# A change to a kernel

A Trainium2 kernel in raw Bass. Each change is traced through the code before it is run; then its result is given, and at the end why.

## The inputs

From the reference program:

~~~python
D_MODEL = 1024
BATCH = 1
SEQ = 128
DEPTH = 1
DEC_BATCH = 1
DEC_SEQ = 1024
PAST_LEN = 256
GRID_W = 64
W_A = 256
W_B = 256
W_C = 512
HEAD_C = 64
H_C = W_C // HEAD_C
D_MIX = W_A + W_B + W_C
CONV_A = 3
CONV_B = 31
LORA_W = 64
LORA_A = 64
N_DIR = 2
OFF_B = 4 * W_A
OFF_C = OFF_B + 3 * W_B
SHIFT_W = 3 * W_C + N_DIR * LORA_W + N_DIR * LORA_A
OFF_G = OFF_C + SHIFT_W
D_IN = OFF_G + W_C
RMS_EPS = 1e-6
LN_EPS = 1e-5
GN_EPS = 64e-5
kernel_name = "hybrid_conv_rwkv7_flow_step"
_drawn_inputs = setup_inputs
def setup_inputs(seed: int = 0) -> dict:
    key = jax.random.key(seed)
    ks = jax.random.split(key, 32)
    nrm = lambda i, shape, s: jax.random.normal(ks[i], shape, jnp.float32) * s
    L = DEPTH
    return {
        'x_prompt': nrm(0, (BATCH, SEQ, D_MODEL), 1.0),
        'x_sample': nrm(1, (DEC_BATCH, DEC_SEQ, D_MODEL), 1.0),
        'c': nrm(2, (DEC_BATCH, D_MODEL), 1.0),
        'state_rwkv': nrm(3, (DEC_BATCH, DEPTH, N_DIR, H_C, HEAD_C, HEAD_C), 0.3),
        'c_ctx': nrm(4, (D_MODEL,), 1.0),
        'ada_w': nrm(5, (L, D_MODEL, 3 * D_MODEL), 0.5 * D_MODEL ** -0.5),
        'ada_b': nrm(6, (L, 3 * D_MODEL), 0.02),
        'g_pre': 1.0 + nrm(7, (L, D_MODEL), 0.05),
        'g_post': 1.0 + nrm(8, (L, D_MODEL), 0.05),
        'w_in': nrm(9, (L, D_MODEL, D_IN), D_MODEL ** -0.5),
        'conv_a': nrm(10, (L, CONV_A, W_A), CONV_A ** -0.5),
        'conv_b': nrm(11, (L, CONV_B, W_B), CONV_B ** -0.5),
        'conv_b_bias': nrm(12, (L, W_B), 0.02),
        'ln_b_g': 1.0 + nrm(13, (L, W_B), 0.05),
        'ln_b_b': nrm(14, (L, W_B), 0.02),
        'mu': jax.random.uniform(ks[15], (L, SHIFT_W), jnp.float32, 0.1, 0.9),
        'w0': jax.random.uniform(ks[16], (L, N_DIR, W_C), jnp.float32, -4.0, 1.0),
        'w2': nrm(17, (L, N_DIR, LORA_W, W_C), 0.1 * LORA_W ** -0.5),
        'a0': nrm(18, (L, N_DIR, W_C), 0.5),
        'a2': nrm(19, (L, N_DIR, LORA_A, W_C), 0.1 * LORA_A ** -0.5),
        'k_k': 0.85 + nrm(20, (L, W_C), 0.05),
        'k_a': 1.0 + nrm(21, (L, W_C), 0.05),
        'r_k': nrm(22, (L, H_C, HEAD_C), 0.1),
        'gn_g': 1.0 + nrm(23, (L, W_C), 0.05),
        'gn_b': nrm(24, (L, W_C), 0.02),
        'w_out': nrm(25, (L, D_MIX, D_MODEL), D_MIX ** -0.5),
    }
def setup_inputs(seed=0):
    import zlib
    import numpy as np
    out = dict(_drawn_inputs(seed))
    spreads = {}
    factors = {'state_rwkv': 7.734,
     'g_post': 3.986,
     'conv_b_bias': 8.0,
     'ln_b_g': 8.0,
     'ln_b_b': 49.869,
     'w2': 4.072,
     'gn_g': 5.306,
     'gn_b': 24.182}
    for name, (base, spread) in spreads.items():
        noise = np.random.default_rng([zlib.crc32(name.encode()), seed]).standard_normal(out[name].shape)
        drawn = base * np.exp(spread * noise) if base else spread * noise
        out[name] = __import__('jax').numpy.asarray(drawn.astype(out[name].dtype))
    for name, factor in factors.items():
        out[name] = (out[name] * factor).astype(out[name].dtype)
    return out
~~~

## The kernel

This version passes the check below. Parts that the changes do not touch are left out, as marked.

~~~python
from contextlib import ExitStack
import concourse.bass as bass
from concourse import mybir
# ... lines 4 to 9 stand in the diff
SEQ, DEC_SEQ = 128, 1024
GRID_W = 64
ROWS = DEC_SEQ // GRID_W
TP, TS = 2, 132
W = TS + DEC_SEQ + 2
NB = 3
NC = W // NB
D_MIX = 1024
CONV_A, CONV_B = 3, 31
HEAD = 64
C = 64
PAIRS = 4
LEVELS = 6
UNROLL = 4
# ... lines 24 to 27 left out
for _name, _rows in (("c_ctx", 8), ("c", 8), ("g_pre", 8), ("conv_b_bias", 2), ("ln_b_g", 2), ("ln_b_b", 2),
                     ("mu", 14), ("w0", 8), ("a0", 8), ("k_k", 4), ("k_a", 4), ("r_k", 4), ("gn_g", 4),
                     ("gn_b", 4), ("conv_a", 6)):
    VEC_ROWS[_name] = (_n, _rows)
# ... lines 32 to 48 stand in the diff
           [(k, TS + 512 * g, 512, 1 + 4 * g, 1) for g in range(2) for k in range(KT)]
def hybrid_step_kernel(nc, x_prompt, x_sample, c, state_rwkv, c_ctx, ada_w, ada_b, g_pre, g_post, w_in,
                       conv_a, conv_b, conv_b_bias, ln_b_g, ln_b_b, mu, w0, w2, a0, a2, k_k, k_a,
                       r_k, gn_g, gn_b, w_out, y_prompt, y_sample, new_state):
    ctx = ExitStack()
# ... lines 54 to 74 stand in the diff
        smod = sb("smod", 16)
        hmu = sb("hmu", 14)
        omu = sb("omu", 14)
        shf = sb("shf", KT, 2)
        scl = sb("scl", KT, 2)
        small = sb("small", 36)
        epst = sb("epst", 4)
# ... lines 82 to 87 stand in the diff
        a2s = sb("a2s", 512)
        def carve(start=0):
            at = [start]
            def take(*shape):
                n = 1
                for s in shape:
                    n *= s
                v = arena[:, at[0]:at[0] + n]
                at[0] += n
                assert at[0] <= ARENA, at[0]
                if len(shape) == 1:
                    return v
                names = "abcd"[:len(shape)]
                return v.rearrange(f"p ({' '.join(names)}) -> p {' '.join(names)}",
                                   **{names[i]: shape[i] for i in range(len(shape))})
# ... lines 103 to 105 left out
        def col(name, i):
            return cols(name)[:, i:i + 1]
# ... lines 108 to 151 left out
        l_st = [ssem(f"state_ready_{d}") for d in DIRS]
        nums = [s.num for s in step_sems]
# ... lines 154 to 167 stand in the diff
            s = part1.enter_context(nc.semaphore(name))
            sems1.append(s.num)
            return s
        sems1 = []
        s_vec = sem1("vectors_landed")
        s_w2 = sem1("lora_landed")
        s_x = [sem1(f"x_landed_{i}") for i in range(3)]
# ... lines 175 to 180 stand in the diff
        s_const = sem1("constants_built")
        s_pool = sem1("pool_chain")
# ... lines 183 to 190 left out
        s_sc = sem1("scale_shift_ready")
        s_ss = sem1("squares_summed")
        s_ms = sem1("mean_square_ready")
        s_sd = sem1("x_deviation_ready")
# ... lines 195 to 201 stand in the diff
        s_gb = sem1("gate_b_ready")
        s_xa = sem1("xa_copied")
        s_cx = sem1("cg_times_xa_ready")
        s_bg = sem1("bg_applied")
        s_ya = sem1("ya_ready")
        s_raw = sem1("raw_copied")
        s_sum = sem1("neighbours_summed")
        s_mix = sem1("shift_mixed")
# ... lines 210 to 214 left out
        s_lv = sem1("ln_variance_summed")
        s_ls = sem1("ln_deviation_ready")
# ... lines 217 to 239 stand in the diff
            @block.sync
            def _(sp):
                def flat(a):
                    names = "abcd"[:len(a.shape)]
# ... lines 244 to 250 left out
                def spill(first, tiles, ready, count, spilled):
                    sp.wait_ge(ready, count)
                    sp.dma_start(mix_dram[first:first + 2].rearrange("m p w -> p m w"), tiles).then_inc(spilled, 16)
                for n, (kind, k) in enumerate(LOADS):
# ... lines 255 to 258 left out
                    slot = ring[:, n % RING, :]
# ... lines 260 to 264 left out
                    else:
                        at = 256 * PIECES[k][1]
                        sp.dma_start(slot.rearrange("p (k n) -> p k n", k=KT),
                                     w_in[0, :, at:at + 256].rearrange("(k p) n -> p k n", p=P)).then_inc(s_wl[n % RING], 16)
                    if n == 0:
                        for s in range(2):
                            sp.dma_start(adab[s:s + 1, :], ada_b[:, 0:2048]).then_inc(s_adab, 16)
                            sp.dma_start(grow[s:s + 1, :], ada_b[:, 2048:3072]).then_inc(s_adab, 16)
                            sp.dma_start(gpost[s:s + 1, :], g_post).then_inc(s_adab, 16)
# ... lines 274 to 285 stand in the diff
                sp.wait_ge(s_sb, 16)
            @block.gpsimd
            def _(pool):
                n_pool = [0]
                def link(ins):
                    n_pool[0] += 1
                    ins.then_inc(s_pool, 1)
                    pool.wait_ge(s_pool, n_pool[0])
                link(pool.memset(blocks, 1.0))
                for l in range(7):
                    b = 1 << l
                    m = blocks[:, l, :].rearrange("p (n b) -> p n b", b=b)
                    link(pool.affine_select(out=m, in_=m, compare_op=ALU.is_ge, fill=0.0, base=0,
                                            pattern=[[-b, P // b], [0, b]], channel_multiplier=1))
                    link(pool.affine_select(out=m, in_=m, compare_op=ALU.is_ge, fill=0.0, base=b - 1,
                                            pattern=[[b, P // b], [0, b]], channel_multiplier=-1))
# ... lines 302 to 307 left out
                for n, (sign, base) in enumerate(((1, -1), (1, 0), (-1, -1), (-1, 0))):
                    link(pool.affine_select(out=triw[:, n, :], in_=triw[:, n, :], compare_op=ALU.is_ge, fill=0.0,
                                            base=base, pattern=[[sign, P]], channel_multiplier=-sign))
                for d in range(2):
                    for half in range(2):
                        r = slice(64 * half, 64 * half + 64)
                        for slot, kind in enumerate((0, 1, 0)):
# ... lines 315 to 330 stand in the diff
                act.dma_start(xtok[:, 0, :], x_prompt[0]).then_inc(s_x[0], 16)
                act.dma_start(xtok[:, 1:5, :], xs[:, 0:4, :]).then_inc(s_x[1], 16)
                act.dma_start(xtok[:, 5:9, :], xs[:, 4:8, :]).then_inc(s_x[2], 16)
# ... lines 334 to 336 left out
                act.activation(small[:, 18:34], vec[:, 0:16], ACT.Tanh, scale=0.5).then_inc(s_tm, 1)
                for i in range(9):
                    if i in (0, 1, 5):
                        act.wait_ge(s_x[(0, 1, 5).index(i)], 16)
                    if i:
                        act.wait_ge(s_ss, i)
                    act.activation(junk, xtok[:, i, :], ACT.Square, accum_out=ss[:, i:i + 1]).then_inc(s_ss, 1)
# ... lines 344 to 396 stand in the diff
                    if MIX0 + 5 <= j <= MIX0 + 8:
                        kk_norm(j - MIX0 - 5)
                    if j == MIX0 + 13:
                        act.wait_ge(s_mix, 13)
                        act.activation(lwT, lwT, ACT.Tanh).then_inc(s_lwt, 1)
            @block.tensor
            def _(pe):
# ... lines 404 to 409 left out
                for k in range(KT):
                    pe.wait_ge(s_wl[k % RING], 16 * (k // RING + 1))
                    for b in range(4):
                        last = pe.matmul(ps[0:2, b, :], mods[:, k, :], ring[:, k % RING, 512 * b:512 * b + 512],
                                         start=(k == 0), stop=(k == KT - 1))
                    last.then_inc(s_wu, 1)
                pe.wait_ge(s_row, 1)
                for m in range(16):
                    last = pe.transpose(ps[:, 4, 2 * m:2 * m + 2], row[:, P * m:P * m + P], eye[0:2, 0:2])
# ... lines 419 to 428 stand in the diff
                    for n in range(NB):
                        cut = slice(n * NC, (n + 1) * NC)
                        if n:
                            pe.wait_ge(s_lx, n)
                        pe.matmul(ps[:, 6, 0:NC], ones[:, :], T[:, 4, cut], start=True, stop=False)
                        pe.matmul(ps[:, 6, 0:NC], ones[:, :], T[:, 5, cut], start=False, stop=True).then_inc(s_lm, 1)
                        pe.wait_ge(s_lq, n + 1)
                        if n:
# ... lines 437 to 466 stand in the diff
                            n = LOADS.index(("gate", k // 2))
                            if k % 2 == 0:
                                pe.wait_ge(s_wl[n % RING], 16 * (n // RING + 1))
                            for b in range(2):
                                at = D_MODEL * (k % 2) + 512 * b
                                last = pe.matmul(ps[0:2, 6 + b, :], mods[:, k, :], ring[:, n % RING, at:at + 512],
                                                 start=(k == 0), stop=(k == KT - 1))
                            if k % 2:
                                last.then_inc(s_gu, 1)
                    if j == MIX0:
# ... lines 477 to 482 stand in the diff
                def link(ins):
                    n_dve[0] += 1
                    ins.then_inc(s_dve, 1)
                    dve.wait_ge(s_dve, n_dve[0])
# ... lines 487 to 502 left out
                for i in range(9):
                    dve.tensor_scalar(xtok[:, i, :], xtok[:, i, :], rs[:, i:i + 1], None, ALU.mult).then_inc(s_xn, 1)
                dve.wait_ge(s_wu, KT)
                dve.wait_ge(s_adab, 96)
                dve.tensor_tensor(row, ps[0:2, 0:4, :].rearrange("p b n -> p (b n)"), adab, ALU.add).then_inc(s_row, 1)
                dve.wait_ge(s_at, 1)
                cols4 = ps[:, 4, 0:32].rearrange("p (m s) -> p m s", s=2)
                dve.tensor_copy(shf[:, :, :], cols4[:, 0:KT, :])
                dve.scalar_tensor_tensor(out=scl[:, :, :], in0=cols4[:, KT:, :], scalar=1.0,
# ... lines 512 to 522 stand in the diff
                    for t in order[first:last]:
                        w = cb[:, 2 * t + g:2 * t + g + 1]
# ... lines 525 to 528 left out
                        for at, n, step in ((TP, SEQ, 1), (TS, ROWS, GRID_W)):
# ... lines 530 to 533 left out
                            done = dve.scalar_tensor_tensor(out=o[:, a:b], in0=x[:, a + off * step:b + off * step], scalar=w,
                                                            in1=o[:, a:b], op0=ALU.mult, op1=ALU.add)
                        if t == order[-1]:
                            done.then_inc(s_cv, 1)
# ... lines 538 to 544 stand in the diff
                        w = cah[:, 2 * t + g:2 * t + g + 1]
                        dve.scalar_tensor_tensor(out=o[:, TP:TP + SEQ], in0=x[:, TP + off:TP + SEQ + off], scalar=w,
                                                 in1=o[:, TP:TP + SEQ], op0=ALU.mult, op1=ALU.add)
# ... lines 548 to 550 left out
                def layer_norm():
                    for n in range(NB):
                        cut = slice(n * NC, (n + 1) * NC)
                        dve.wait_ge(s_lm, n + 1)
# ... lines 555 to 563 stand in the diff
                    for g in range(2):
                        dve.wait_ge(s_lt, g + 1)
                        link(dve.scalar_tensor_tensor(out=T[:, 2 + g, :], in0=T[:, 2 + g, :], scalar=1.0, in1=T[:, g, :],
# ... lines 567 to 576 stand in the diff
                    if j == 2 * GATE_AFTER + 1:
                        dve.wait_ge(s_gu, KT // 2)
                        link(dve.tensor_tensor(grow, ps[0:2, 6:8, :].rearrange("p b n -> p (b n)"), grow, ALU.add))
                        dve.tensor_tensor(grow, grow, gpost, ALU.mult).then_inc(s_gr, 1)
# ... lines 581 to 631 stand in the diff
        take = carve()
        LEV = range(1, LEVELS)
        ls = take(2, P)
        xw = take(PAIRS, 2, C)
# ... lines 636 to 642 left out
        GL = [take(PAIRS, 3, C) for _ in DIRS]
        GR = [[take(PAIRS, 4, C) for _ in DIRS] for _ in range(2)]
# ... lines 645 to 647 left out
        X = [take(PAIRS, P) for _ in DIRS]
        Y = [take(PAIRS, P) for _ in DIRS]
        PX = [take(PAIRS, P) for _ in DIRS]
        KB = [take(PAIRS, 2, C) for _ in DIRS]
        SU = [take(2, PAIRS, 2, C) for _ in DIRS]
        RH = [take(PAIRS, C) for _ in DIRS]
        VD = [xw, av]
        stin = [v.rearrange("p a b c -> p (a b c)") for v in KB]
        sout = PX
        s_set = sem("scan_buffers_set")
        s_so = sem("final_state_transposed")
        s_sc2 = sem("final_state_copied")
        s_sz = sem("state_staging_zero")
        s_sl = sem("state_landed")
        s_st = sem("state_transposed")
        s_ns = sem("new_state_stored")
# ... lines 664 to 670 stand in the diff
                dve.memset(ls, 0.0)
# ... lines 672 to 911 left out
                    def link(ins):
                        n_pool[0] += 1
                        ins.then_inc(l_pool, 1)
                        pool.wait_ge(l_pool, n_pool[0])
# ... lines 916 to 957 left out
                    def link(ins):
                        n_dve[0] += 1
                        ins.then_inc(l_dve, 1)
                        dve.wait_ge(l_dve, n_dve[0])
# ... lines 962 to 1101 left out
        PC, SC = SEQ // C, DEC_SEQ // C
# ... lines 1103 to 1107 left out
        with nc.Block() as block:
# ... lines 1109 to 1133 left out
            def _(dve):
# ... lines 1135 to 1142 left out
        with nc.Fori(0, SC // UNROLL - 1) as i:
            at = [first_columns(TS, SC, UNROLL * i + n) for n in range(UNROLL + 1)]
            steps(at[:-1], at[1:])
        last = [first_columns(TS, SC, n) for n in range(SC - UNROLL, SC)]
        steps(last, last[1:] + [None])
        take = carve()
# ... lines 1149 to 1162 stand in the diff
        first_col = [TP if i == 0 else TS + P * (i - 1) for i in range(9)]
        needs = [4 * ((at + P - 1) // NC + 1) for at in first_col]
        s_gl = sem("gate_c_landed")
        s_wo = sem("w_out_landed")
        s_ab = sem("branches_landed")
        s_gg = sem("gate_rows_landed")
        f_dve = sem("final_dve_chain")
        f_pm = sem("gn_mean_summed")
        f_xc = sem("gn_centred")
        f_sq = sem("gn_squared")
        f_pv = sem("gn_variance_summed")
# ... lines 1174 to 1180 stand in the diff
        f_yc = sem("yc_ready")
        f_bq = sem("bonus_scaled")
        f_pb = sem("bonus_summed")
        f_bd = sem("bonus_ready")
        s_xr = [sem(f"residual_landed_{i}") for i in range(XO)]
        s_o = sem("output_multiplied")
        s_oq = sem("output_squared")
        s_os = sem("output_deviation_ready")
# ... lines 1189 to 1191 left out
        with nc.Block() as block:
            @block.sync
            def _(sp):
# ... lines 1195 to 1216 left out
            def _(pe):
# ... lines 1218 to 1255 left out
                def output(i):
                    if i == 0:
                        pe.wait_ge(s_ab, 16)
                        pe.wait_ge(s_wo, 16)
                    pe.wait_ge(f_yc, needs[i])
                    at = first_col[i]
                    if i >= 2:
                        pe.wait_ge(s_og, i - 1)
                    for k in range(8):
                        src = yab[:, k, at:at + P] if k < 4 else y[:, k - 4, at:at + P]
                        for b in range(2):
# ... lines 1267 to 1278 stand in the diff
                for i in range(2, 9):
                    output(i)
            @block.scalar
            def _(act):
                def bonus_keys(a):
                    act.activation(q[:, a, :], q[:, a, :], ACT.Copy, scale=col("r_k", a)).then_inc(f_bq, 1)
# ... lines 1285 to 1289 left out
                def affine(n):
                    a, cut = BLOCKS[n]
# ... lines 1292 to 1311 left out
                for b in range(NB):
# ... lines 1313 to 1315 left out
                    if b < NB - 1:
                        for n in range(4 * b + 4, 4 * b + 8):
                            square(n)
                for i in range(9):
# ... lines 1320 to 1330 stand in the diff
                    pool.tensor_tensor(y[:, a, cut], y[:, a, cut], vT[:, a, cut], ALU.add).then_inc(f_bo, 1)
            @block.vector
            def _(dve):
                def centre(n):
                    a, cut = BLOCKS[n]
                    dve.wait_ge(f_pm, n + 1)
                    dve.scalar_tensor_tensor(out=y[:, a, cut], in0=ps[:, 4, 0:NC], scalar=-1.0 / HEAD, in1=y[:, a, cut],
                                             op0=ALU.mult, op1=ALU.add).then_inc(f_xc, 1)
# ... lines 1339 to 1343 left out
                def normalise(n):
                    a, cut = BLOCKS[n]
# ... lines 1346 to 1391 left out
    for i, shape in enumerate(_OUTS):
# ... lines 1393 to 1396 left out
~~~

## The check

Each version is built for the chip and then run in the instruction-level simulator with its race detector on. The run must end, and the outputs must be finite and agree with the reference within bounds. A version can fail by a data race, a semaphore race, a deadlock, NaN or inf, wrong values, a read of memory that it has not written, or a refusal by the build. The simulator fills memory that was never written with NaN and refuses most reads of bytes that still belong to an earlier tile.

## Change 1, to the kernel above

~~~diff
--- before.py
+++ after.py
@@ -4,6 +4,7 @@
 ALU = mybir.AluOpType
 ACT = mybir.ActivationFunctionType
 F32 = mybir.dt.float32
+F32R = mybir.dt.float32r
 P = 128
 D_MODEL = 1024
 KT = D_MODEL // P
@@ -32,17 +33,15 @@
     _n += _rows
 N_VEC = _n
 N_CB = 2 * CONV_B
-PIECES = [("u2", 5), ("u1", 4), ("gb", 6), ("xa", 0), ("cg", 2), ("bg", 1), ("ga", 3),
-          ("mix", 7), ("mix", 8), ("mix", 9), ("mix", 10), ("mix", 11), ("mix", 12), ("mix", 13),
-          ("gc", 14), ("gc", 15)]
+PIECES = [("gc", 14), ("gc", 15), ("u2", 5), ("u1", 4), ("gb", 6), ("xa", 0), ("cg", 2), ("bg", 1), ("ga", 3),
+          ("mix", 7), ("mix", 8), ("mix", 9), ("mix", 10), ("mix", 11), ("mix", 12), ("mix", 13)]
 TILES = [kind for kind, _ in PIECES for _ in range(2)]
 MIX0 = TILES.index("mix")
 MIXES = TILES.count("mix")
-GC0 = TILES.index("gc")
 RING = 3
 PIECE = 2048
 N_ADA = KT
-GATE_AFTER = 5
+GATE_AFTER = 2
 LOADS = [("ada", k) for k in range(KT)] + [("z", n) for n in range(GATE_AFTER)] + \
         [("gate", k) for k in range(KT // 2)] + [("z", n) for n in range(GATE_AFTER, len(PIECES))]
 HT_BANKS = [(k, TP, P, 0, 0) for k in range(KT)] + \
@@ -54,21 +53,33 @@
     with ctx:
         def sb(name, *shape):
             return ctx.enter_context(nc.sbuf_tensor(name, [P, *shape], F32))
+        def place(tensor):
+            return nc.sbuf_base - tensor_bytes(tensor)
+        def tensor_bytes(tensor):
+            n = 4
+            for size in tensor.shape[1:]:
+                n *= size
+            return n
+        def rounded(name, at, *shape):
+            return nc.alloc_sbuf_tensor_at(name, [P, *shape], F32R, offset=at)[:, :, :]
         def sem(name):
             return ctx.enter_context(nc.semaphore(name))
         ps = ctx.enter_context(nc.psum_tensor("ps", [P, 8, 512], F32))
         gate_dram = nc.dram_tensor("gate_scratch", [2, D_MODEL], F32, kind="Internal").ap()
         mix_dram = nc.dram_tensor("mix_scratch", [8, P, W], F32, kind="Internal").ap()
         hT = sb("hT", KT, W)
+        hT_at = place(hT)
         y = hT[:, 0:4, :]
         q = hT[:, 4:8, :]
         zc = sb("zc", 18, W)
-        rT, kT, vT, kkT = (zc[:, 4 * n:4 * n + 4, :] for n in range(4))
+        zc_at = place(zc)
+        vT, kT, rT, kkT = (zc[:, 4 * n:4 * n + 4, :] for n in range(4))
         lwT, laT = zc[:, 16, :], zc[:, 17, :]
         zflat = zc[:, :, :].rearrange("p a w -> p (a w)")
         xtok = zflat[:, 0:9 * D_MODEL].rearrange("p (i d) -> p i d", i=9)
-        ARENA = 19400
+        ARENA = 19520
         arena = sb("arena", ARENA)
+        arena_at = place(arena)
         vec = sb("vec", N_VEC)
         cb = sb("cb", N_CB)
         cah = sb("cah", 6)
@@ -82,6 +93,7 @@
         lvl = sb("lvl", LEVELS, P)
         eye = sb("eye", P)
         heads = sb("heads", P)
+        back = sb("back", P)
         ones = sb("ones", P)
         tri = sb("tri", 2, 3, C)
         w2s = sb("w2s", 512)
@@ -154,14 +166,27 @@
         assert nums == list(range(nums[0], nums[0] + len(nums)))
         take = carve()
         ring = take(RING, PIECE)
-        T = take(10, W)
-        va, vb = T[:, 0, 0:P], T[:, 0, P:2 * P]
-        junk = T[:, 1, 0:D_MODEL]
-        spare = T[:, 2:6, :].rearrange("p a w -> p (a w)")
+        whi = take(2, PIECE)
+        lo2 = take(4, W)
+        raw = take(2, W)
+        nsum = take(W)
+        kn = take(W)
+        w_rest = rounded("weights_rest", arena_at, RING, PIECE)
+        w_round = rounded("weights_rounded", arena_at + 4 * RING * PIECE, 2, PIECE)
+        lo2_r = rounded("input_rest_2", arena_at + 4 * (RING + 2) * PIECE, 4, W)
+        kk_r = rounded("input_rest_1", zc_at + 4 * 12 * W, 4, W)
+        hi_of_h = rounded("input_rounded", hT_at, KT, W)
+        lo_full = [kkT[:, k, :] if k < 4 else lo2[:, k - 4, :] for k in range(KT)]
+        lo_of_h = [kk_r[:, k, :] if k < 4 else lo2_r[:, k - 4, :] for k in range(KT)]
+        T = zc[:, 0:8, :]
+        xa, ya = rT, zc[:, 16:18, :]
+        va, vb = raw[:, 0, 0:P], raw[:, 0, P:2 * P]
+        junk = kn[:, 0:D_MODEL]
+        spare = rT.rearrange("p a w -> p (a w)")
         row, adab = spare[0:2, 0:2048], spare[0:2, 2048:4096]
-        grow, gpost = T[0:2, 8, 0:D_MODEL], T[0:2, 9, 0:D_MODEL]
-        blocks = T[:, 6, 0:7 * P].rearrange("p (l j) -> p l j", l=7)
-        triw = T[:, 7, 0:4 * P].rearrange("p (l j) -> p l j", l=4)
+        grow, gpost = zc[0:2, 16, 0:D_MODEL], zc[0:2, 17, 0:D_MODEL]
+        blocks = raw[:, 1, 0:7 * P].rearrange("p (l j) -> p l j", l=7)
+        triw = nsum[:, 0:4 * P].rearrange("p (l j) -> p l j", l=4)
         ss, rs = small[:, 0:9], small[:, 9:18]
         part1 = ExitStack()
         def sem1(name):
@@ -175,6 +200,10 @@
         s_adab = sem1("ada_b_landed")
         s_wl = [sem1(f"weights_landed_{i}") for i in range(RING)]
         s_wu = sem1("weights_used")
+        s_wh = sem1("weights_rounded")
+        s_wo1 = sem1("weights_rest_ready")
+        s_hf = sem1("hT_copied_full")
+        s_hs = [sem1("hT_rest_by_pool"), sem1("hT_rest_by_dve")]
         s_gu = sem1("gate_weights_used")
         s_gr = sem1("gate_row_ready")
         s_gst = sem1("gate_row_stored")
@@ -195,7 +224,6 @@
         s_xn = sem1("x_normalised")
         s_xt = sem1("x_transposed")
         s_ha = sem1("hT_written_by_act")
-        s_hd = sem1("hT_written_by_dve")
         s_z = sem1("tile_projected")
         s_th = sem1("tanh_ready")
         s_glu = sem1("glu_ready")
@@ -217,23 +245,27 @@
         s_lr = sem1("ln_scaled")
         s_lt = sem1("ln_tanh_ready")
         s_yb = sem1("yb_ready")
-        s_kk = sem1("kk_scaled")
         s_kq = sem1("kk_squared")
         s_ks = sem1("kk_square_summed")
         s_kd = sem1("kk_deviation_ready")
+        s_kr = sem1("kk_deviation_inverted")
+        s_kp = sem1("kk_deviation_spread")
         s_kn = sem1("kk_normalised")
+        s_zero = sem1("scan_outputs_zero")
         s_gc = sem1("gate_c_ready")
         s_sa = sem1("ya_spilled")
         s_sb = sem1("yb_spilled")
         s_sg = sem1("gate_c_spilled")
         def dest(m):
-            return zc[:, m if m < 12 else m + 4, :]
+            return zc[:, m + 8 if m < 4 else m if m < 8 else m - 8 if m < 12 else m + 4, :]
         def zbanks(j):
             return ps[:, NB * (j % 2):NB * (j % 2) + NB, 0:NC]
         def as3(a):
             return a.rearrange("p (n w) -> p n w", n=NB)
         def read_by(j):
             i = j - TILES.index(TILES[j])
+            if TILES[j] == "u2":
+                i += TILES.count("gc")
             return {"u2": s_th, "u1": s_glu, "gb": s_gb, "xa": s_xa, "cg": s_cx, "bg": s_bg, "ga": s_ya,
                     "mix": s_raw, "gc": s_gc}[TILES[j]], i + 1
         with nc.Block() as block:
@@ -274,12 +306,14 @@
                     if (kind, k) == ("z", GATE_AFTER + 1):
                         sp.wait_ge(s_gr, 1)
                         sp.dma_start(gate_dram, grow).then_inc(s_gst, 16)
+                    if (kind, k) == ("z", 4):
+                        spill(4, T[:, 4:6, :], s_gc, 2, s_sg)
+                    if (kind, k) == ("z", 5):
+                        spill(6, T[:, 6:8, :], s_gc, 4, s_sg)
                     if (kind, k) == ("z", MIX0 // 2 + RING):
-                        spill(0, kkT[:, 0:2, :], s_ya, 2, s_sa)
+                        spill(0, ya, s_ya, 2, s_sa)
                     if (kind, k) == ("z", MIX0 // 2 + RING + 1):
                         spill(2, T[:, 6:8, :], s_yb, 2, s_sb)
-                spill(4, T[:, 4:6, :], s_gc, 2, s_sg)
-                spill(6, T[:, 6:8, :], s_gc, 4, s_sg)
                 sp.wait_ge(s_gst, 16)
                 sp.wait_ge(s_sg, 32)
                 sp.wait_ge(s_sa, 16)
@@ -315,16 +349,36 @@
                             link(pool.tensor_copy(tri[r, d, slot, :], triw[r, 2 * d + kind, r]))
                 for n, e in enumerate((RMS_EPS, LN_EPS, KK_EPS, GN_EPS)):
                     pool.memset(epst[:, n:n + 1], e)
+                link(pool.memset(back[:, :], 0.0))
+                for a in range(4):
+                    link(pool.affine_select(out=back[:, :], in_=back[:, :], compare_op=ALU.not_equal, fill=1.0, base=-32 * a,
+                                            pattern=[[-16, 2], [0, HEAD]], channel_multiplier=1))
                 for a in (0, TS - 2, W - 2):
-                    last = pool.memset(hT[:, :, a:a + 2], 0.0)
+                    pool.memset(hT[:, :, a:a + 2], 0.0)
+                    pool.memset(kkT[:, :, a:a + 2], 0.0)
+                    last = pool.memset(lo2[:, :, a:a + 2], 0.0)
                 last.then_inc(s_const, 1)
-                pool.wait_ge(s_yb, 2)
-                for m in range(MIXES):
-                    if m >= 2:
-                        pool.wait_ge(s_mix, m - 1)
-                    pool.wait_ge(s_raw, m + 1)
-                    raw = T[:, 8 + m % 2, :]
-                    pool.tensor_tensor(T[:, 2 + m % 2, 1:W - 1], raw[:, 0:W - 2], raw[:, 2:W], ALU.add).then_inc(s_sum, 1)
+                for n in range(0, len(HT_BANKS), 2):
+                    k, at, w, _, s = HT_BANKS[n]
+                    pool.wait_ge(s_hf, n + 1)
+                    pool.tensor_tensor(lo_of_h[k][:, at:at + w], lo_full[k][:, at:at + w], hT[:, k, at:at + w],
+                                       ALU.subtract).then_inc(s_hs[0], 1)
+                def split_rest(p):
+                    slot = ring[:, LOADS.index(("z", p)) % RING, :]
+                    pool.wait_ge(s_wh, p + 1)
+                    pool.tensor_tensor(w_rest[:, LOADS.index(("z", p)) % RING, :], slot, whi[:, p % 2, :], ALU.subtract).then_inc(s_wo1, 1)
+                split_rest(0)
+                for j in range(len(TILES)):
+                    if j % 2 == 0 and j // 2 + 1 < len(PIECES):
+                        split_rest(j // 2 + 1)
+                    m = j - MIX0
+                    if m >= 0:
+                        if m:
+                            pool.wait_ge(s_mix, m)
+                        pool.wait_ge(s_raw, m + 1)
+                        pool.tensor_tensor(nsum[:, 1:W - 1], raw[:, m % 2, 0:W - 2], raw[:, m % 2, 2:W], ALU.add).then_inc(s_sum, 1)
+                pool.wait_ge(s_z, len(TILES))
+                pool.memset(hT[:, :, :], 0.0).then_inc(s_zero, 1)
             @block.scalar
             def _(act):
                 xs = x_sample[0].rearrange("(i p) d -> p i d", p=P)
@@ -344,53 +398,68 @@
                 act.wait_ge(s_ms, 1)
                 act.activation(ss, ss, ACT.Sqrt).then_inc(s_sd, 1)
                 act.wait_ge(s_sc, 1)
-                for n in range(0, len(HT_BANKS), 2):
+                for n in range(len(HT_BANKS)):
                     k, at, w, _, s = HT_BANKS[n]
                     act.wait_ge(s_xt, n + 1)
-                    act.activation(hT[:, k, at:at + w], ps[:, n % 4, 0:w], ACT.Identity,
+                    act.activation(hi_of_h[:, k, at:at + w], ps[:, n % 8, 0:w], ACT.Identity,
                                    bias=shf[:, k, s:s + 1], scale=scl[:, k, s:s + 1]).then_inc(s_ha, 1)
-                def kk_norm(m):
-                    act.wait_ge(s_kk, m + 1)
-                    act.activation(T[:, 0, :], kkT[:, m, :], ACT.Square).then_inc(s_kq, 1)
+                def round_weights(p):
+                    n = LOADS.index(("z", p))
+                    act.wait_ge(s_wl[n % RING], 16 * (n // RING + 1))
+                    if p >= 2:
+                        act.wait_ge(s_z, 2 * (p - 1))
+                    act.activation(w_round[:, p % 2, :], ring[:, n % RING, :], ACT.Copy).then_inc(s_wh, 1)
+                def kk_norm(a):
+                    act.wait_ge(s_mix, 5 + a)
+                    act.wait_ge(s_sa, 16)
+                    if a:
+                        act.wait_ge(s_ks, NB * a)
+                    act.activation(zc[:, 17, :], kT[:, a, :], ACT.Square, scale=col("k_k", a)).then_inc(s_kq, 1)
+                    r = slice(32 * a, 32 * a + 32)
                     for n in range(NB):
-                        act.wait_ge(s_ks, NB * m + n + 1)
-                        if n == 0 and m:
-                            act.wait_ge(s_kn, m)
-                        act.activation(T[:, 1, n * NC:(n + 1) * NC], ps[:, 6 + n % 2, 0:NC], ACT.Sqrt,
-                                       bias=epst[:, 2:3]).then_inc(s_kd, 1)
+                        act.wait_ge(s_ks, NB * a + n + 1)
+                        act.activation(kn[r, n * NC:(n + 1) * NC], ps[r, 6 + n % 2, 0:NC], ACT.Sqrt,
+                                       bias=epst[r, 2:3]).then_inc(s_kd, 1)
                 def layer_norm():
-                    act.wait_ge(s_gst, 16)
                     for n in range(NB):
                         cut = slice(n * NC, (n + 1) * NC)
                         act.wait_ge(s_lx, n + 1)
                         act.activation(T[:, 2:4, cut], T[:, 0:2, cut], ACT.Square).then_inc(s_lq, 1)
                         act.wait_ge(s_lv, n + 1)
-                        act.activation(T[:, 8, cut], ps[:, 7, 0:NC], ACT.Sqrt, bias=epst[:, 1:2]).then_inc(s_ls, 1)
+                        act.activation(raw[:, 0, cut], ps[:, 7, 0:NC], ACT.Sqrt, bias=epst[:, 1:2]).then_inc(s_ls, 1)
                     for g in range(2):
                         act.wait_ge(s_lr, g + 1)
                         act.activation(T[:, 2 + g, :], T[:, g, :], ACT.Tanh, scale=0.5).then_inc(s_lt, 1)
+                round_weights(0)
                 for j, kind in enumerate(TILES):
                     h, z = j % 2, zbanks(j)
+                    i = j - TILES.index(kind)
+                    if h == 0 and j // 2 + 1 < len(PIECES):
+                        round_weights(j // 2 + 1)
                     if kind in ("u2", "gb", "ga", "gc", "xa", "mix"):
                         act.wait_ge(s_z, j + 1)
                     if kind == "u2":
                         act.activation(as3(T[:, h, :]), z, ACT.Tanh, scale=0.5).then_inc(s_th, 1)
                     elif kind == "gb":
+                        if h == 0:
+                            act.wait_ge(s_sg, 32)
                         act.activation(as3(T[:, 6 + h, :]), z, ACT.Tanh, scale=0.5).then_inc(s_th, 1)
                     elif kind == "xa":
-                        act.activation(as3(vT[:, h, :]), z, ACT.Copy).then_inc(s_xa, 1)
+                        act.activation(as3(xa[:, h, :]), z, ACT.Copy).then_inc(s_xa, 1)
                     elif kind == "ga":
-                        act.activation(as3(vT[:, 2 + h, :]), z, ACT.Tanh, scale=0.5).then_inc(s_th, 1)
+                        act.activation(as3(xa[:, 2 + h, :]), z, ACT.Tanh, scale=0.5).then_inc(s_th, 1)
                     elif kind == "mix":
-                        m = j - MIX0
-                        if m >= 2:
-                            act.wait_ge(s_sum, m - 1)
-                        act.activation(as3(dest(m)), z, ACT.Copy, scale=omu[:, m:m + 1])
-                        act.activation(as3(T[:, 8 + m % 2, :]), z, ACT.Copy).then_inc(s_raw, 1)
+                        if i < 2:
+                            act.wait_ge(s_ya, i + 1)
+                        if i == 4:
+                            act.wait_ge(s_yb, 2)
+                        if i == 6:
+                            act.wait_ge(s_sb, 16)
+                        if i >= 2:
+                            act.wait_ge(s_sum, i - 1)
+                        act.activation(as3(dest(i)), z, ACT.Copy, scale=omu[:, i:i + 1])
+                        act.activation(as3(raw[:, i % 2, :]), z, ACT.Copy).then_inc(s_raw, 1)
                     elif kind == "gc":
-                        i = j - GC0
-                        if i == 2:
-                            act.wait_ge(s_sb, 16)
                         act.activation(as3(T[:, 4 + i, :]), z, ACT.Tanh, scale=0.5).then_inc(s_th, 1)
                     if j == MIX0 - 1:
                         layer_norm()
@@ -419,10 +488,12 @@
                 last.then_inc(s_at, 1)
                 pe.wait_ge(s_xn, 9)
                 for n, (k, at, w, i0, _) in enumerate(HT_BANKS):
-                    if n >= 4:
-                        pe.wait_ge((s_ha, s_hd)[n % 2], (n - 4) // 2 + 1)
+                    if n == 4:
+                        pe.wait_ge(s_sc, 1)
+                    if n >= 8:
+                        pe.wait_ge(s_hf, n - 7)
                     for i in range(w // P):
-                        last = pe.transpose(ps[:, n % 4, P * i:P * i + P], xtok[:, i0 + i, P * k:P * k + P], eye[:, :])
+                        last = pe.transpose(ps[:, n % 8, P * i:P * i + P], xtok[:, i0 + i, P * k:P * k + P], eye[:, :])
                     last.then_inc(s_xt, 1)
                 def layer_norm():
                     pe.wait_ge(s_cv, 2)
@@ -437,30 +508,35 @@
                             pe.wait_ge(s_ls, n)
                         pe.matmul(ps[:, 7, 0:NC], ones[:, :], T[:, 2, cut], start=True, stop=False)
                         pe.matmul(ps[:, 7, 0:NC], ones[:, :], T[:, 3, cut], start=False, stop=True).then_inc(s_lv, 1)
-                def kk_norm(m):
-                    pe.wait_ge(s_kq, m + 1)
+                def kk_norm(a):
+                    pe.wait_ge(s_kq, a + 1)
                     for n in range(NB):
                         if n == 2:
-                            pe.wait_ge(s_kd, NB * m + 1)
-                        elif m:
-                            pe.wait_ge(s_kd, NB * m)
-                        pe.matmul(ps[:, 6 + n % 2, 0:NC], heads[:, :], T[:, 0, n * NC:(n + 1) * NC],
+                            pe.wait_ge(s_kd, NB * a + 1)
+                        elif a:
+                            pe.wait_ge(s_kd, NB * a)
+                        pe.matmul(ps[32 * a:32 * a + 32, 6 + n % 2, 0:NC], heads[:, 48:80], zc[:, 17, n * NC:(n + 1) * NC],
                                   start=True, stop=True).then_inc(s_ks, 1)
                 pe.wait_ge(s_const, 2)
                 pe.wait_ge(s_w2, 32)
-                pe.wait_ge(s_ha, 12)
-                pe.wait_ge(s_hd, 12)
+                for by in range(2):
+                    pe.wait_ge(s_hs[by], len(HT_BANKS) // 2)
                 for j in range(len(TILES)):
-                    n = LOADS.index(("z", j // 2))
-                    slot = ring[:, n % RING, :].rearrange("p (k n) -> p k n", k=KT)
+                    p = j // 2
+                    cut = slice(P * (j % 2), P * (j % 2) + P)
+                    w_hi = w_round[:, p % 2, :].rearrange("p (k n) -> p k n", k=KT)
+                    w_lo = w_rest[:, LOADS.index(("z", p)) % RING, :].rearrange("p (k n) -> p k n", k=KT)
                     if j % 2 == 0:
-                        pe.wait_ge(s_wl[n % RING], 16 * (n // RING + 1))
+                        pe.wait_ge(s_wh, p + 1)
+                        pe.wait_ge(s_wo1, p + 1)
                     if j >= 2:
                         pe.wait_ge(*read_by(j - 2))
                     for b in range(NB):
+                        o, cols_b = ps[:, NB * (j % 2) + b, 0:NC], slice(NC * b, NC * (b + 1))
                         for k in range(KT):
-                            last = pe.matmul(ps[:, NB * (j % 2) + b, 0:NC], slot[:, k, P * (j % 2):P * (j % 2) + P],
-                                             hT[:, k, NC * b:NC * (b + 1)], start=(k == 0), stop=(k == KT - 1))
+                            pe.matmul(o, w_hi[:, k, cut], hi_of_h[:, k, cols_b], start=(k == 0), stop=False)
+                            pe.matmul(o, w_hi[:, k, cut], lo_of_h[k][:, cols_b], start=False, stop=False)
+                            last = pe.matmul(o, w_lo[:, k, cut], hi_of_h[:, k, cols_b], start=False, stop=(k == KT - 1))
                     last.then_inc(s_z, 1)
                     if j == 2 * GATE_AFTER - 1:
                         for k in range(KT):
@@ -477,6 +553,15 @@
                         layer_norm()
                     if MIX0 + 5 <= j <= MIX0 + 8:
                         kk_norm(j - MIX0 - 5)
+                pe.wait_ge(s_kr, 1)
+                for a in range(PAIRS):
+                    r = slice(32 * a, 32 * a + 32)
+                    for n in range(NB):
+                        at = NB * a + n
+                        if at >= 2:
+                            pe.wait_ge(s_kn, at - 1)
+                        pe.matmul(ps[:, 6 + at % 2, 0:NC], back[r, :], kn[r, n * NC:(n + 1) * NC],
+                                  start=True, stop=True).then_inc(s_kp, 1)
             @block.vector
             def _(dve):
                 n_dve = [0]
@@ -512,11 +597,15 @@
                                          in1=cols("g_pre").unsqueeze(2).to_broadcast([P, KT, 2]),
                                          op0=ALU.add, op1=ALU.mult).then_inc(s_sc, 1)
                 dve.wait_ge(s_sc, 1)
-                for n in range(1, len(HT_BANKS), 2):
+                for n in range(len(HT_BANKS)):
                     k, at, w, _, s = HT_BANKS[n]
-                    dve.wait_ge(s_xt, n + 1)
-                    dve.tensor_scalar(hT[:, k, at:at + w], ps[:, n % 4, 0:w], scl[:, k, s:s + 1], shf[:, k, s:s + 1],
-                                      ALU.mult, ALU.add).then_inc(s_hd, 1)
+                    dve.wait_ge(s_ha, n + 1)
+                    dve.tensor_scalar(lo_full[k][:, at:at + w], ps[:, n % 8, 0:w], scl[:, k, s:s + 1], shf[:, k, s:s + 1],
+                                      ALU.mult, ALU.add).then_inc(s_hf, 1)
+                    if n % 2:
+                        dve.wait_ge(s_hf, n + 1)
+                        dve.tensor_tensor(lo_of_h[k][:, at:at + w], lo_full[k][:, at:at + w], hT[:, k, at:at + w],
+                                          ALU.subtract).then_inc(s_hs[1], 1)
                 def conv_taps(g, first, last):
                     x, o = T[:, 2 + g, :], T[:, 4 + g, :]
                     order = [CONV_B // 2] + [t for t in range(CONV_B) if t != CONV_B // 2]
@@ -538,7 +627,7 @@
                         else:
                             link(done)
                 def conv_a_half(g):
-                    x, o = vT[:, g, :], kkT[:, g, :]
+                    x, o = xa[:, g, :], ya[:, g, :]
                     link(dve.tensor_scalar(o, x, cah[:, 2 + g:3 + g], None, ALU.mult))
                     xg, og = (a[:, TS:TS + DEC_SEQ].rearrange("p (r w) -> p r w", w=GRID_W) for a in (x, o))
                     for t, off in ((0, -1), (2, 1)):
@@ -555,9 +644,9 @@
                         dve.tensor_tensor(T[:, 0:2, cut], T[:, 4:6, cut],
                                           ps[:, 6, 0:NC].unsqueeze(1).to_broadcast([P, 2, NC]), ALU.subtract).then_inc(s_lx, 1)
                         dve.wait_ge(s_ls, n + 1)
-                        link(dve.reciprocal(T[:, 8, cut], T[:, 8, cut]))
+                        link(dve.reciprocal(raw[:, 0, cut], raw[:, 0, cut]))
                         link(dve.tensor_tensor(T[:, 0:2, cut], T[:, 0:2, cut],
-                                               T[:, 8, cut].unsqueeze(1).to_broadcast([P, 2, NC]), ALU.mult))
+                                               raw[:, 0, cut].unsqueeze(1).to_broadcast([P, 2, NC]), ALU.mult))
                     for g in range(2):
                         dve.tensor_scalar(T[:, g, :], T[:, g, :], col("ln_b_g", g), col("ln_b_b", g),
                                           ALU.mult, ALU.add).then_inc(s_lr, 1)
@@ -567,10 +656,6 @@
                                                       op0=ALU.add, op1=ALU.mult))
                         dve.scalar_tensor_tensor(out=T[:, 6 + g, :], in0=T[:, 2 + g, :], scalar=0.25, in1=T[:, 6 + g, :],
                                                  op0=ALU.mult, op1=ALU.mult).then_inc(s_yb, 1)
-                def kk_norm(m):
-                    dve.wait_ge(s_kd, NB * (m + 1))
-                    link(dve.reciprocal(T[:, 1, :], T[:, 1, :]))
-                    dve.tensor_tensor(kkT[:, m, :], kkT[:, m, :], T[:, 1, :], ALU.mult).then_inc(s_kn, 1)
                 for j, kind in enumerate(TILES):
                     h, z = j % 2, zbanks(j)
                     i = j - TILES.index(kind)
@@ -581,51 +666,53 @@
                     if kind in ("u1", "gb", "cg", "bg", "ga", "gc"):
                         dve.wait_ge(s_z, j + 1)
                     if kind == "u1":
-                        dve.wait_ge(s_th, h + 1)
+                        dve.wait_ge(s_th, 5 + h)
                         dve.scalar_tensor_tensor(out=as3(T[:, 2 + h, :]), in0=as3(T[:, h, :]), scalar=1.0, in1=z,
                                                  op0=ALU.add, op1=ALU.mult).then_inc(s_glu, 1)
                         dve.wait_ge(s_glu, h + 1)
+                        dve.wait_ge(s_sg, 32)
                         conv_taps(h, 0, 12)
                     elif kind == "gb":
-                        dve.wait_ge(s_th, 3 + h)
+                        dve.wait_ge(s_th, 7 + h)
                         dve.scalar_tensor_tensor(out=as3(T[:, 6 + h, :]), in0=as3(T[:, 6 + h, :]), scalar=1.0, in1=z,
                                                  op0=ALU.add, op1=ALU.mult).then_inc(s_gb, 1)
                         conv_taps(0, 12 + 10 * h, 22 + 9 * h)
                     elif kind == "cg":
                         dve.wait_ge(s_xa, h + 1)
-                        dve.tensor_tensor(as3(vT[:, h, :]), as3(vT[:, h, :]), z, ALU.mult).then_inc(s_cx, 1)
+                        dve.tensor_tensor(as3(xa[:, h, :]), as3(xa[:, h, :]), z, ALU.mult).then_inc(s_cx, 1)
                         dve.wait_ge(s_cx, h + 1)
+                        dve.wait_ge(s_gst, 16)
                         conv_a_half(h)
                         conv_taps(1, 12 + 6 * h, 18 + 6 * h)
                     elif kind == "bg":
-                        dve.tensor_tensor(as3(kkT[:, h, :]), as3(kkT[:, h, :]), z, ALU.mult).then_inc(s_bg, 1)
+                        dve.tensor_tensor(as3(ya[:, h, :]), as3(ya[:, h, :]), z, ALU.mult).then_inc(s_bg, 1)
                         if h:
                             conv_taps(1, 24, 31)
                     elif kind == "ga":
-                        dve.wait_ge(s_th, 5 + h)
-                        link(dve.scalar_tensor_tensor(out=as3(vT[:, 2 + h, :]), in0=as3(vT[:, 2 + h, :]), scalar=1.0, in1=z,
+                        dve.wait_ge(s_th, 9 + h)
+                        link(dve.scalar_tensor_tensor(out=as3(xa[:, 2 + h, :]), in0=as3(xa[:, 2 + h, :]), scalar=1.0, in1=z,
                                                       op0=ALU.add, op1=ALU.mult))
                         dve.wait_ge(s_bg, h + 1)
-                        dve.tensor_tensor(kkT[:, h, :], kkT[:, h, :], vT[:, 2 + h, :], ALU.mult).then_inc(s_ya, 1)
+                        dve.tensor_tensor(ya[:, h, :], ya[:, h, :], xa[:, 2 + h, :], ALU.mult).then_inc(s_ya, 1)
                         if h:
                             layer_norm()
                     elif kind == "mix":
                         dve.wait_ge(s_sum, i + 1)
                         o = dest(i)[:, 1:W - 1]
-                        dve.scalar_tensor_tensor(out=o, in0=T[:, 2 + i % 2, 1:W - 1], scalar=hmu[:, i:i + 1], in1=o,
+                        dve.scalar_tensor_tensor(out=o, in0=nsum[:, 1:W - 1], scalar=hmu[:, i:i + 1], in1=o,
                                                  op0=ALU.mult, op1=ALU.add).then_inc(s_mix, 1)
-                        if 4 <= i < 8:
-                            if i == 4:
-                                dve.wait_ge(s_sa, 16)
-                            dve.wait_ge(s_mix, i + 1)
-                            dve.tensor_scalar(kkT[:, i - 4, :], kT[:, i - 4, :], col("k_k", i - 4), None,
-                                              ALU.mult).then_inc(s_kk, 1)
-                        if 5 <= i < 9:
-                            kk_norm(i - 5)
+                        if i == 9:
+                            dve.wait_ge(s_kd, NB * PAIRS)
+                            dve.reciprocal(kn, kn).then_inc(s_kr, 1)
                     elif kind == "gc":
-                        dve.wait_ge(s_th, 7 + i)
+                        dve.wait_ge(s_th, i + 1)
                         dve.scalar_tensor_tensor(out=as3(T[:, 4 + i, :]), in0=as3(T[:, 4 + i, :]), scalar=1.0, in1=z,
                                                  op0=ALU.add, op1=ALU.mult).then_inc(s_gc, 1)
+                for at in range(NB * PAIRS):
+                    a, cut = at // NB, slice(at % NB * NC, at % NB * NC + NC)
+                    dve.wait_ge(s_kp, at + 1)
+                    dve.scalar_tensor_tensor(out=kkT[:, a, cut], in0=kT[:, a, cut], scalar=col("k_k", a),
+                                             in1=ps[:, 6 + at % 2, 0:NC], op0=ALU.mult, op1=ALU.mult).then_inc(s_kn, 1)
         assert sems1 == list(range(sems1[0], sems1[0] + len(sems1)))
         nc.all_engine_barrier(sems_to_clear=range(sems1[0], sems1[-1] + 1))
         part1.close()
@@ -664,7 +751,6 @@
         with nc.Block() as block:
             @block.vector
             def _(dve):
-                dve.memset(hT[:, :, :], 0.0)
                 for d in DIRS:
                     dve.memset(Ub[d], 0.0)
                     dve.memset(SU[d], 0.0)
@@ -1149,14 +1235,13 @@
         gt = take(4, W)
         sq = take(2, NC)
         sd = take(NC)
-        back = take(P)
         XO = 3
         xr = take(XO, D_MODEL)
         gout = take(2, D_MODEL)
         gg = take(2, D_MODEL)
         jk = take(D_MODEL)
         yab = kkT
-        wo = zflat[:, 0:8 * D_MODEL].rearrange("p (k n) -> p k n", k=8)
+        wo = zflat[:, 4 * W:4 * W + 8 * D_MODEL].rearrange("p (k n) -> p k n", k=8)
         ss2, rs2 = small[:, 0:9], small[:, 9:18]
         BLOCKS = [(a, slice(b * NC, (b + 1) * NC)) for b in range(NB) for a in range(4)]
         GT_PARTS = [slice(b * NC, (b + 1) * NC) for b in range(NB)]
@@ -1174,7 +1259,6 @@
         f_sd = sem("gn_deviation_ready")
         f_rs = sem("gn_deviation_inverted")
         f_pr = sem("gn_deviation_spread")
-        f_bk = sem("spread_matrix_built")
         f_n = sem("gn_normalised")
         f_af = sem("gn_scaled")
         f_bo = sem("gn_bonus_added")
@@ -1267,12 +1351,11 @@
                             last = pe.matmul(ps[:, 2 * (i % 2) + b, :], src, wo[:, k, 512 * b:512 * b + 512],
                                              start=(k == 0), stop=(k == 7))
                     last.then_inc(s_o, 1)
-                pe.wait_ge(f_bk, 5)
                 statistics(0)
                 spreads(0)
                 statistics(1)
+                output(0)
                 spreads(1)
-                output(0)
                 statistics(2)
                 output(1)
                 spreads(2)
@@ -1320,11 +1403,6 @@
                     mean_square(i)
             @block.gpsimd
             def _(pool):
-                pool.memset(back, 0.0).then_inc(f_bk, 1)
-                for a in range(4):
-                    pool.wait_ge(f_bk, a + 1)
-                    pool.affine_select(out=back, in_=back, compare_op=ALU.not_equal, fill=1.0, base=-32 * a,
-                                       pattern=[[-16, 2], [0, HEAD]], channel_multiplier=1).then_inc(f_bk, 1)
                 for n, (a, cut) in enumerate(BLOCKS):
                     pool.wait_ge(f_af, n + 1)
                     pool.wait_ge(f_bd, n + 1)
~~~

### Trace

1. The diff, in order.
- F32R added; PIECES now starts with gc; GATE_AFTER 2. TILES: gc 0-3, u2 4-5, u1 6-7, gb 8-9, xa 10-11, cg 12-13, bg 14-15, ga 16-17, mix 18-31; MIX0 = 18.
- F32R aliases hi_of_h, w_rest, w_round, lo2_r, kk_r over hT, arena, zc; vT and rT swap; T moves to zc[0:8]; xa = zc[8:12], ya = zc[16:18]; `back` becomes its own tensor.
- New semaphores s_wh, s_wo1, s_hf, s_hs, s_kr, s_kp, s_zero; s_hd, s_kk, f_bk go.
- dest and read_by re-indexed; gc spills move to ("z",4), ("z",5).
- Pool: back, rest subtraction, split_rest, nsum, hT memset.
- Act, PE, DVE: hT over 8 banks, three matmuls per k, kk_norm on 32-partition slices, spread through back.
- Final part: wo at 4W, output(0) before spreads(1), back block removed.

2. Space. W = 1158. The first carve takes 6144 + 4096 + 4632 + 2316 + 1158 + 1158 = 19504 ≤ 19520. SBUF grows by 480 + 512 bytes; the total cannot be formed from the printed lines.

3. Early aliases. xtok covers zc columns 0-9215, below 8W = 9264. row and adab lie in 9264-13359, inside rT. grow and gpost are rows 16, 17; `dve.wait_ge(s_gst, 16)` precedes conv_a_half, which writes ya there. blocks and triw are Pool's own, done before s_const.

4. hT banks. n runs 0-23, bank n % 8. Bank 0 reuse after `row`: PE has waited s_row. Bank 4 held cols4: `if n == 4: pe.wait_ge(s_sc, 1)`; s_sc rides the last DVE reader. Act and DVE read one bank: `dve.wait_ge(s_ha, n + 1)` puts DVE after Act. PE at n = 8 waits s_hf ≥ 1, at n = 23 s_hf ≥ 16, which is DVE's read of n = 15, bank 7. Pool (even n) waits s_hf ≥ n+1, DVE (odd n) the same; each gives 12, and PE waits 12 on both. Pad columns of hT, kkT, lo2 come from Pool memsets before its subtractions; the semaphore sits on the last memset only. Whether the simulator carries writes between an F32R alias and its F32 tensor, and whether the build accepts them, the Trainium skill does not say; no verdict rests on that.

5. Weight ring. LOADS: ada 0-7, z0 = 8, z1 = 9, gates 10-13, z2 = 14, z15 = 27. round_weights(p) waits s_wl; for p = 2 it waits s_z ≥ 2, tiles 0 and 1, the readers of w_round[0]. split_rest(p) waits s_wh ≥ p+1; whi[p % 2] is rewritten at p+2 only after s_z ≥ 2p+2, and PE waited s_wo1 ≥ p+1 before those tiles. SP's slot-reuse waits are left out. Is there a cycle at p = 2? Act at j = 2 needs load 14, in slot 2, freed by gate 1, which PE consumes after j = 3. PE at j = 2, 3 needs s_gc ≥ 1, 2 (DVE j = 0, 1, behind Act j = 0, 1, already issued), s_wh ≥ 2 and s_wo1 ≥ 2. The gate matmuls then run, and the cycle does not form. Banks 6, 7 for the gate are free since s_hs.

6. read_by and s_th. s_th counts: gc 1-4, u2 5-6, gb 7-8, ga 9-10. read_by(4) gives 0+4+1 = 5; DVE waits 5+h, 7+h, 9+h, i+1. All agree.

7. gc spills. SP waits s_gc ≥ 2 after z4 and ≥ 4 after z5. z5 (load 17, slot 2) needs tiles 4, 5 done; these need s_gc ≥ 3, 4 and z2 only. DVE at j = 5 waits s_gu ≥ 4, met after PE's j = 3. DVE at j = 6 waits s_sg ≥ 32, the full count of both DMAs; PE tiles 4, 5 do not depend on it. T[4:8] writers (conv_taps, gb) both wait 32. No hang here.

8. xa into rT overwrites row and adab, read long before s_sc; PE's s_z carries that order to Act.

9. mix destinations: m 0-3 → rows 8-11, 4-7 → rows 4-7, 8-11 → rows 0-3, 12-13 → rows 16, 17. Rows 8, 9 (xa[0:2]): `wait_ge(s_ya, i + 1)`. Rows 10, 11 at i = 2, 3: s_ya ≥ 2 already waited. Rows 4, 5: s_yb ≥ 2 at i = 4; rows 6, 7: s_sb at i = 6; rows 0-3 follow both. Row 16 at i = 12: Act waited s_sa in kk_norm. Row 17 at i = 13 was read by PE's kk_norm(3); Act waited s_ks ≥ 12 at j = 26. raw[0] at i = 0: Act's own layer_norm waited s_lr ≥ 2, after DVE's linked reads. nsum: Pool waits s_mix ≥ m; DVE waits s_sum ≥ i+1.

10. The ya spill is at ("z", 12), load 24, slot 0, needing piece 9 (tiles 18, 19) done; Act first waits s_sa at j = 23. The yb spill follows z13, needing tiles 20, 21; Act waits s_sb at j = 24, after round_weights(13). Both are reachable.

11. kk_norm writes row 17 after Act's wait on s_mix and s_sa, and for a > 0 s_ks ≥ 3a. PE writes `ps[32a:32a+32, 6 + n % 2]`; n = 0, 2 use bank 6, n = 1 bank 7. n = 2 waits s_kd ≥ 3a+1, Act's read of n = 0. Act reads bank 6 (n = 0) while PE writes bank 7, then bank 7 while PE writes bank 6. For a > 0, s_kd ≥ 3a covers all earlier reads. For a = 0, banks 6, 7 were last read in layer_norm; s_kq comes after Act's i = 4 wait on s_yb. heads[:, 48:80] gives 16 columns per head, matching back's ones at rows 32a and 32a+16. a = 3 starts at partition 96, a position the Trainium skill's TensorE page lists as legal; builder limits are not printed.

12. Spread. DVE at i = 9 waits s_kd ≥ 12 (Act j = 26), inverts kn, s_kr. PE then issues `matmul(ps[:, 6 + at % 2], back[r], kn[r])`. The PSUM page of the Trainium skill warns that different row tiles must not write one bank together. at = 3 (a = 1, bank 7) runs beside at = 2 (bank 6); its bank's earlier writer at = 1 is closed by s_kn ≥ 2, which followed s_kp ≥ 2. DVE reads one PSUM input. kkT held lo_of_h, read by PE tiles; s_kp ≥ 1 comes from a later matmul, and matmuls finish in order. kT rows 4-7 were written by DVE's mix ops; DVE itself never waits s_mix, but s_kd ≥ 12 follows Act's wait on s_mix ≥ 8, which orders them.

13. Pool loop: at j = 18, split_rest(10) waits s_wh ≥ 11 (Act j = 18, s_z ≥ 18) before sum 0; Act needs s_sum ≥ 1 only at j = 20, after round_weights(11). No cycle. The hT memset waits s_z ≥ 32 and precedes the all-engine barrier.

14. Final part. wo covers rows 4 to 11 (4632-12823), kT and rT, leaving vT in rows 0-3 for Pool's add and kkT from 13896. output(0) needs f_yc ≥ 4 ((2+127)//386+1 = 1), block column 0, which follows spreads(0). Whether Act or DVE order f_yc behind spreads(1), and which banks bonus uses against banks 0, 1, is in lines left out. The removed f_bk waits are replaced by linked Pool steps before the barrier.

15. Weighing. No printed line shows a fault certain on every schedule. Possible ones, by order met: a build refusal over F32R operands or partition 96, then an ordering gap in the left-out SP waits or final block. The riskiest new access is the banks 6, 7 spread from different row tiles, closed by `pe.wait_ge(s_kn, at - 1)`. The forecast is a pass, with moderate confidence.

Verdict before the run: it passes the check (chance of passing: 52 in 100).

### Result

The version read memory that it had not written, or went out of bounds.

~~~text
RuntimeError: Attempt to read data for sbuf tensor hT (id: 6) accessed memory that's potentially conflicting with
  - input_rounded_53 (line 64, 
~~~

## Trying a fix

The message, cut after "line 64,", refuses a read named hT on bytes of `input_rounded`, allocated in `rounded`. Act writes `hi_of_h`; after `s_hf`, Pool (even n) and DVE (odd n) subtract `hT[:, k, at:at + w]`, which reads those bytes. PE's ada matmuls read `ring` earlier although `weights_rest` overlaps it, so the last write, not the overlap, likely decides. The change's subtractions therefore need `hi_of_h`. The slip recurs: `split_rest` reads `whi`, written as `w_round`; PE reads pads of `hi_of_h`, `kk_r`, `lo2_r`, which Pool zeroed as `hT`, `kkT`, `lo2`. A repair must read each byte by the name that last wrote it. Renaming the reads keeps the rounded split; copying the zeroed pads in place hands them to the F32R names.

~~~diff
--- before.py
+++ after.py
@@ -355,17 +355,17 @@
                                             pattern=[[-16, 2], [0, HEAD]], channel_multiplier=1))
                 for a in (0, TS - 2, W - 2):
-                    pool.memset(hT[:, :, a:a + 2], 0.0)
-                    pool.memset(kkT[:, :, a:a + 2], 0.0)
-                    last = pool.memset(lo2[:, :, a:a + 2], 0.0)
+                    for full, part in ((hT, hi_of_h), (kkT, kk_r), (lo2, lo2_r)):
+                        link(pool.memset(full[:, :, a:a + 2], 0.0))
+                        last = pool.tensor_copy(part[:, :, a:a + 2], full[:, :, a:a + 2])
                 last.then_inc(s_const, 1)
                 for n in range(0, len(HT_BANKS), 2):
                     k, at, w, _, s = HT_BANKS[n]
                     pool.wait_ge(s_hf, n + 1)
-                    pool.tensor_tensor(lo_of_h[k][:, at:at + w], lo_full[k][:, at:at + w], hT[:, k, at:at + w],
+                    pool.tensor_tensor(lo_of_h[k][:, at:at + w], lo_full[k][:, at:at + w], hi_of_h[:, k, at:at + w],
                                        ALU.subtract).then_inc(s_hs[0], 1)
                 def split_rest(p):
                     slot = ring[:, LOADS.index(("z", p)) % RING, :]
                     pool.wait_ge(s_wh, p + 1)
-                    pool.tensor_tensor(w_rest[:, LOADS.index(("z", p)) % RING, :], slot, whi[:, p % 2, :], ALU.subtract).then_inc(s_wo1, 1)
+                    pool.tensor_tensor(w_rest[:, LOADS.index(("z", p)) % RING, :], slot, w_round[:, p % 2, :], ALU.subtract).then_inc(s_wo1, 1)
                 split_rest(0)
                 for j in range(len(TILES)):
@@ -605,5 +605,5 @@
                     if n % 2:
                         dve.wait_ge(s_hf, n + 1)
-                        dve.tensor_tensor(lo_of_h[k][:, at:at + w], lo_full[k][:, at:at + w], hT[:, k, at:at + w],
+                        dve.tensor_tensor(lo_of_h[k][:, at:at + w], lo_full[k][:, at:at + w], hi_of_h[:, k, at:at + w],
                                           ALU.subtract).then_inc(s_hs[1], 1)
                 def conv_taps(g, first, last):
~~~

Every printed read of split data now uses the name that wrote it last: `hi_of_h`, `w_round`, and the three pad ranges. Ring reloads and the final `hT` memset return bytes to the F32 names before F32 reads. Nine more `link` steps keep `s_pool` consistent, and `s_const` still gets one increment from this block; no space is added. The risks are F32R inputs on Pool and DVE, and the later stages, which the failed run never reached, above all the moved `output(0)`. Chance of passing: 66 in 100.

The patched version passed the check.

The run confirms the renamed reads together with the pad copies; no run tested the `whi` rename or the pads alone, and the patched version was not run on a chip. The reads keep their addresses and the copies put zeros onto zeros, so the program computes the same and only the check is quiet. The split is kept, and the name `whi` is left unused. Nine `link` waits are added on Pool.

## Why change 1 failed

The stated check refuses most reads of bytes that still belong to an earlier tile; here those were bytes last written under another tensor's name. In the passing kernel hT was written and read under one name, with no alias. If `place` returns hT's offset, as the reported overlap indicates, s_ha and s_hf already order write before read on the same bytes, so the code points to the checker alone objecting; not run on a chip.

The trace in hindsight. Step 4 named the place and dropped it: "Whether the simulator carries writes between an F32R alias and its F32 tensor ... no verdict rests on that." The last clause is false: the forecast of a pass rested on it. The stated check bears on exactly this: most reads of bytes that still belong to an earlier tile are refused. The step traced semaphores but did not set the name of each read against the name that last wrote hT's bytes. It also accepted the pad memsets, and step 5 passed `whi` against `w_round`, without that question. Step 15's "No printed line shows a fault certain on every schedule" is false: the refused read comes on every schedule, before the spread that the step ranked as riskiest. The counts (19504, load indices, s_th values, 4632-12823) recount correctly. The feared F32R build refusal did not occur, and the patched version passes with the partition-96 and spread lines untouched.

To carry over. When a change places a second tensor over existing bytes with `alloc_sbuf_tensor_at`, list for each read the name under which those bytes, pad columns included, were last written; a read under the other name was refused here even with the semaphores in order.
